# A change to a kernel

A Trainium2 kernel in raw Bass. Each change is traced through the code before it is run; then its result is given, and at the end why.

## The inputs

From the reference program:

~~~python
D_MODEL = 1024
BATCH = 1
SEQ = 512
DEPTH = 1
N_META = 16
D_MIX = D_MODEL
HEAD_DIM = 64
D_ATTN = D_MIX // 2
N_ATTN_HEADS = D_ATTN // HEAD_DIM
D_CONV = D_MIX - D_ATTN
N_CONV_GROUPS = D_CONV // HEAD_DIM
CONV_WIDTH = 3
D_FF = 4 * D_MODEL
Q_BLOCK = 128
EPS = 1e-5
NEG_INF = -1e30
D_IN_PROJ = 3 * D_ATTN + N_ATTN_HEADS + 3 * D_CONV
DEPTH_2 = 2
N_A_LAYERS = DEPTH_2 // 2
N_B_LAYERS = DEPTH_2 - N_A_LAYERS
PLE_DIM = 256
SSM_DIM = D_MODEL
SSM_GROUP_DIM = 16
SSM_GROUPS = SSM_DIM // SSM_GROUP_DIM
SSM_STATE = 64
SSM_CHUNK = 128
N_HEADS = 8
REL_BUCKETS = 32
REL_MAX_EXACT = REL_BUCKETS // 2
REL_MAX_DIST = 128
D_FF_2 = 2816
NEG_INF_2 = -1e30
EPS_2 = 1e-6
_drawn_inputs = setup_inputs
def setup_inputs(seed=0):
    out = dict(first_inputs(seed))
    for name, value in second_inputs(seed + 1).items():
        if name != "x":
            out[name + "_2"] = value
    return out
def setup_inputs(seed=0):
    import zlib
    import numpy as np
    out = dict(_drawn_inputs(seed))
    spreads = {}
    factors = {'out_norm_g': 3.296,
     'norm_mlp_g': 3.592,
     'ssm_norm_2': 5.74,
     'ssm_lambda_re_2': 64.0,
     'k_norm_2': 5.32,
     'attn_norm_2': 4.479,
     'q_norm_2': 3.967,
     'lambda_q1_2': 3.354,
     'lambda_k1_2': 6.48,
     'lambda_k2_2': 7.095,
     'ffn_conv_b_2': 2.773,
     'ple_norm_2': 5.587,
     'subln_2': 3.409}
    for name, (base, spread) in spreads.items():
        noise = np.random.default_rng([zlib.crc32(name.encode()), seed]).standard_normal(out[name].shape)
        drawn = base * np.exp(spread * noise) if base else spread * noise
        out[name] = __import__('jax').numpy.asarray(drawn.astype(out[name].dtype))
    for name, factor in factors.items():
        out[name] = (out[name] * factor).astype(out[name].dtype)
    return out
~~~

## The kernel

This version passes the check below. Parts that the changes do not touch are left out, as marked.

~~~python
from contextlib import ExitStack
import numpy as np
import concourse.bass as bass
from concourse import mybir
F32 = mybir.dt.float32
F32R = mybir.dt.float32r
BF16 = mybir.dt.bfloat16
ACT = mybir.ActivationFunctionType
ALU = mybir.AluOpType
AX_X = mybir.AxisListType.X
P = 128
D = 1024
KT = D // P
SEQ = 512
META = 16
TOK = META + SEQ
HALF = TOK // 2
HD = 64
# ... lines 19 to 67 left out
        self.sem, self.base, self.i, self.rate = sem, 0, 0, 0
    def did(self, ins):
        ins.then_inc(self.sem, 1)
        self.base += 1
        return self.base + self.rate * self.i
# ... lines 73 to 88 left out
def build(nc, A, out, ctx):
    def sb(name, shape, dt=F32, c=ctx):
        return c.enter_context(nc.sbuf_tensor(name, shape, dt))
    def sem(name):
        return ctx.enter_context(nc.semaphore(name))
# ... lines 94 to 133 left out
    eps5 = sb("eps5", [P, 1])
# ... lines 135 to 141 left out
    rt = sb("rt", [P, TOK])
# ... lines 143 to 154 left out
    with ExitStack() as c:
        qk1_lo = sb("qk1_lo", [P, 8, TOK], F32R, c)
        o1 = sb("o1", [P, 4, 4, 2, HD + 1], F32, c)
    with ExitStack() as c:
        qkvb = sb("qkvb", [P, 16, TOK], F32, c)
        k1_hi = sb("k1_hi", [P, 4, TOK], F32R, c)
        v1 = sb("v1", [P, 4, 4, 2, HD + 1], F32, c)
        v1m = sb("v1m", [HD, 4, 2, HD + 1], F32, c)
        with ExitStack() as cc:
            ptm = sb("ptm", [HD, 2, P], F32, cc)
# ... lines 165 to 183 left out
        ev = sb("ev", [P, 2, 2048], F32, c)
        cp = sb("cp", [P, 3, 1280], F32, c)
        v_l = sb("v_l", [P, 2, 4, P], F32, c)
        t_l = sb("t_l", [P, 2, 4, P], F32, c)
        x_s = sb("x_s", [P, 2, 4, P + 1], F32, c)
        m4 = sb("m4", [P, 2, 4, P], F32, c)
        st_u = sb("st_u", [P, 2, SEQ], F32, c)
        d_mat = sb("d_mat", [32, 2, 4, 32], F32, c)
        rstd_f = sb("rstd_f", [P, SEQ], F32, c)
    with ExitStack() as c:
        with ExitStack() as cc:
            o1_hi = sb("o1_hi", [P, 4, SEQ], F32R, cc)
        q_tok = sb("q_tok", [P, 2, 4, SEQ], F32, c)
        with ExitStack() as cc:
            o1_lo = sb("o1_lo", [P, 4, SEQ], F32R, cc)
        k_tok = sb("k_tok", [P, 2, 4, SEQ], F32, c)
        v_tok = sb("v_tok", [P, 4, KT * P], F32, c)
        bias0 = sb("bias0", [P, SEQ], F32, c)
        bias1 = sb("bias1", [P, SEQ], F32, c)
        with ExitStack() as cc:
            pt2a = sb("pt2a", [P, SEQ], F32, cc)
        tab = sb("tab", [8, 640], F32, c)
    with ExitStack() as c:
        with ExitStack() as cc:
            pp = sb("pp", [P, 8, SEQ], F32, cc)
        a2_hi = sb("a2_hi", [P, KT, SEQ], F32R, c)
        a2_lo = sb("a2_lo", [P, KT, SEQ], F32R, c)
        p_raw = sb("p_raw", [P, 2, SEQ], F32, c)
        p_hi = sb("p_hi", [P, 2, SEQ], F32R, c)
        p_lo = sb("p_lo", [P, 2, SEQ], F32R, c)
    V_B = [ev[:, b, 1024:2048].rearrange("p (k q j g c) -> p k q j g c", k=2, q=4, j=4, g=2) for b in range(2)]
    C_P = [cp[:, b, :].rearrange("p (k q j g c) -> p k q j g c", k=2, q=4, j=5, g=2) for b in range(3)]
    mix_ev = nc.dram_tensor("mix_ev", (8, P, 2048), F32, kind="Internal").ap()
    mix_cp = nc.dram_tensor("mix_cp", (8, P, 1280), F32, kind="Internal").ap()
    onehot = t1.rearrange("p a b -> p (a b)")[0:33, 0:640]
    fall = nc.dram_tensor("fall", (8, FALL), F32, kind="Internal").ap()
    scratch = nc.dram_tensor("scratch", (8, 640), F32, kind="Internal").ap()
    ps = ctx.enter_context(nc.psum_tensor("ps", [P, 8, SEQ], F32))
    consts_in = sem("consts_in")
    first_in = sem("first_in")
    ones_in = sem("ones_in")
    h_in = [sem(f"h_in{k}") for k in range(4)]
    raw_in = [sem(f"raw_in{k}") for k in range(2)]
    hi_ok = sem("hi_ok")
    lo_ok = sem("lo_ok")
    unit_mm = sem("unit_mm")
    unit_ev = sem("unit_ev")
    h_fin = sem("h_fin")
    sq_ok = sem("sq_ok")
    sum_ok = sem("sum_ok")
    gain_ok = sem("gain_ok")
    stat_mm = sem("stat_mm")
    xhi_ok = sem("xhi_ok")
    xlo_ok = sem("xlo_ok")
    rt_ok = sem("rt_ok")
    rstd_ok = sem("rstd_ok")
    consts_ok = sem("consts_ok")
    wf_ok = sem("wf_ok")
    wflo_ok = sem("wflo_ok")
    f_mm = sem("f_mm")
    f_act = sem("f_act")
    f_ok = sem("f_ok")
    vt_mm = sem("vt_mm")
    q1_ok = sem("q1_ok")
    q1lo_ok = sem("q1lo_ok")
    v1_mm = sem("v1_mm")
    v1_ok = sem("v1_ok")
    fall_out = sem("fall_out")
    fall_in = [sem(f"fall_in{k}") for k in range(2)]
    spread_in = sem("spread_in")
    conv_ok = sem("conv_ok")
    s1_mm = sem("s1_mm")
    n1_ok = sem("n1_ok")
    x1_ok = sem("x1_ok")
    t1_mm = sem("t1_mm")
    t1_ok = sem("t1_ok")
    o1_mm = sem("o1_mm")
    km_ok = sem("km_ok")
    t1m_ok = sem("t1m_ok")
    o1_ok = sem("o1_ok")
    o1s_ok = sem("o1s_ok")
    o1d_ok = sem("o1d_ok")
    o1_rt = sem("o1_rt")
    c1_rt = sem("c1_rt")
    y1_ok = sem("y1_ok")
    y1_mm = sem("y1_mm")
    h1_hi = sem("h1_hi")
    h1_lo = sem("h1_lo")
    c1_sq = sem("c1_sq")
    c1_mm = sem("c1_mm")
    c1_inv = sem("c1_inv")
    c1_b = sem("c1_b")
    c1_y = sem("c1_y")
    c1_hi = sem("c1_hi")
    c1_lo = sem("c1_lo")
    s_mm = sem("s_mm")
    nb_ok = sem("nb_ok")
    exp_ok = sem("exp_ok")
    nrm_ok = sem("nrm_ok")
    pt_mm = sem("pt_mm")
    pt_ok = sem("pt_ok")
    pv_mm = sem("pv_mm")
    pg_mm = sem("pg_mm")
    qn_c = sem("qn_c")
    qn_s = sem("qn_s")
    qn_rt = sem("qn_rt")
    qn_y = sem("qn_y")
    tr_mm = sem("tr_mm")
    qk_ev = sem("qk_ev")
    o_hi = sem("o_hi")
    o_ev = sem("o_ev")
    od_ok = sem("od_ok")
    os_ok = sem("os_ok")
    ov_ok = sem("ov_ok")
    or_ok = sem("or_ok")
    oy_ok = sem("oy_ok")
    oa_ok = sem("oa_ok")
    pp_mm = sem("pp_mm")
    pp_ev = sem("pp_ev")
    wo_mm = sem("wo_mm")
    wo_ev = sem("wo_ev")
    lam_ok = sem("lam_ok")
    ay_ok = sem("ay_ok")
    ahi_ok = sem("ahi_ok")
    alo_ok = sem("alo_ok")
    dve_did = sem("dve_did")
    act_did = sem("act_did")
    pool_did = sem("pool_did")
    pool = Count(pool_did)
    dve = Count(dve_did)
    act = Count(act_did)
    ut_a = sem("ut_a")
    ut_p = sem("ut_p")
    par_v = sem("par_v")
    par_a = sem("par_a")
    bc_in = sem("bc_in")
    den_ok = sem("den_ok")
    inv_ok = sem("inv_ok")
    dt_ok = sem("dt_ok")
    pads_ok = sem("pads_ok")
    e_out = sem("e_out")
    vb_out = sem("vb_out")
    cp_out = sem("cp_out")
    rot_in = [sem(f"rot_in{k}") for k in range(2)]
    vb_in = [sem(f"vb_in{k}") for k in range(2)]
    cp_in = [sem(f"cp_in{k}") for k in range(3)]
    m4_ok = sem("m4_ok")
    vb_mm = sem("vb_mm")
    g_mm = sem("g_mm")
    vl_ok = sem("vl_ok")
    tl_ok = sem("tl_ok")
    v_mm = sem("v_mm")
    v_ev = sem("v_ev")
    xs_ok = sem("xs_ok")
    y_mm = sem("y_mm")
    dm_ok = sem("dm_ok")
    ge_ok = sem("ge_ok")
    un_a = sem("un_a")
    un_p = sem("un_p")
    g_hi = sem("g_hi")
    g_lo = sem("g_lo")
    sig_ok = sem("sig_ok")
    c0_ok = sem("c0_ok")
    cg_ok = sem("cg_ok")
    gel_ok = sem("gel_ok")
    p_in = sem("p_in")
# ... lines 350 to 393 left out
    def products(e, u, bank, hi, lo, k0=0, kt=KT, w0=0, ready=None):
# ... lines 395 to 447 left out
    def square_act(e, n, m, scale=1.0):
        src = h[:, m, REAL]
        if m == 0:
            e.wait_ge(stat_mm, 7 + STEP[n] if n != 2 else 7 + STEP[1])
            e.activation(SUM_AT[n], src, ACT.Square, scale=scale).then_inc(sq_ok, 1)
        else:
            k = sum_no(n, m)
            ge(e, sum_ok, k - 1)
            e.activation(sq[:, k % 2, 0:SEQ], src, ACT.Square, scale=scale).then_inc(sq_ok, 1)
# ... lines 457 to 471 left out
    def x_act(e, n, m, gain, cols=SEQ, hi=x_hi):
        src = h[:, m, TOK - cols:TOK]
        scale = vec(gain, m) if gain else gain_fs[:, m:m + 1]
        e.activation(hi[:, m, 0:cols], src, ACT.Copy, scale=scale).then_inc(xhi_ok, 1)
    def x_dve(e, xn, m, gain, cols=SEQ, hi=x_hi, lo=x_lo):
        src = h[:, m, TOK - cols:TOK]
        scale = vec(gain, m) if gain else gain_fs[:, m:m + 1]
        e.wait_ge(xhi_ok, 8 * xn + m + 1)
        e.scalar_tensor_tensor(lo[:, m, 0:cols], src, scale, hi[:, m, 0:cols], ALU.mult,
                               ALU.subtract).then_inc(xlo_ok, 1)
    def root_act(e, n, eps, cols=SEQ):
        e.wait_ge(stat_mm, 8 + STEP[n])
        ge(e, rstd_ok, STEP[n])
        if cols > SEQ:
            o, i = halves(rt[:, :]), ps[:, 4:6, 0:HALF]
        else:
            o, i = rt[:, 0:cols], ps[:, STAT.get(n, 4), 0:cols]
        e.activation(o, i, ACT.Sqrt, bias=eps[:, 0:1], scale=1.0 / D).then_inc(rt_ok, 1)
    def root_dve(e, n, cols=SEQ):
        e.wait_ge(rt_ok, STEP[n] + 1)
        to = rstd_f[:, :] if n == 2 else rstd[:, 0:cols]
        e.reciprocal(to, rt[:, 0:cols]).then_inc(rstd_ok, 1)
# ... lines 494 to 510 left out
    def wide_dve(e, u, to, scale=None):
# ... lines 512 to 514 left out
        if scale:
            e.scalar_tensor_tensor(halves(to), at, scale, halves(rstd[:, :]), ALU.mult, ALU.mult).then_inc(unit_ev, 1)
# ... lines 517 to 541 left out
    def f_scalar(e):
        e.wait_ge(f_ok, 1)
        n = act.did(e.activation(t0[0:8, 1, :], t0[0:8, 0, :], ACT.Abs))
        e.wait_ge(act_did, n)
        n = act.did(e.activation(t1[0:8, 0, :], t0[0:8, 1, :], ACT.Exp, scale=-1.0))
        e.wait_ge(act_did, n)
        e.activation(t1[0:8, 1, :], t1[0:8, 0, :], ACT.Ln, bias=1.0).then_inc(f_act, 1)
# ... lines 549 to 601 left out
    def values1_act(e, p):
        e.wait_ge(v1_mm, p + 1)
        e.activation(v1[:, p, :, :, 0:HD], ps[:, 5 + p % 2, :].rearrange("p (j h c) -> p j h c", j=4, h=2),
                     ACT.Copy).then_inc(v1_ok, 1)
        for hh in range(2):
            r = slice(32 * hh, 32 * hh + META)
            e.activation(v1m[r, p, hh, 0:HD], ps[r, 7, p * P + HD * hh:p * P + HD * hh + HD], ACT.Copy).then_inc(v1_ok, 1)
# ... lines 609 to 614 left out
    def meta1_at(g):
        return ps[0:HD, 7 if g < 10 else 4, 256 + P * (g % 2):256 + P * (g % 2) + P]
# ... lines 617 to 621 left out
    def out1_pe(e, m, order, first=True, last=True):
        u = Unit(U_OUT1 + m)
        if first:
            e.wait_ge(lo_ok, u.n(1))
            e.wait_ge(unit_ev, u.n(-3))
        for k in order:
            w = slice(k * P, (k + 1) * P)
            if m == 0:
                e.wait_ge(c1_lo if k >= 4 else h1_lo, k % 4 + 1)
            for n, (wt, x) in enumerate(((w_hi, a_hi), (w_hi, a_lo), (w_lo, a_hi))):
                ins = e.matmul(ps[:, u.slot, :], wt[:, u.slot, w], x[:, k, :], start=(first and k == order[0] and n == 0),
                               stop=(last and k == order[-1] and n == 2))
        if last:
            ins.then_inc(unit_mm, 1)
    def attention1(e, who):
        def pe_scores(g):
# ... lines 638 to 643 left out
            r = [slice(HD * hh, HD * hh + HD) for hh in range(2)]
# ... lines 645 to 683 left out
                    turned = ps[:, 5 + hh, j * P:(j + 1) * P]
                    if g < BARE:
                        e.transpose(turned, real_at(g, hh, j), ident[:, :])
                    else:
                        e.matmul(turned, real_at(g, hh, j), ident[:, :], start=True, stop=True)
            for hh in range(2):
                last = e.matmul(meta1_at(g)[32 * hh:32 * hh + 32, :], metas_at(g, hh), ident[:, :], start=True, stop=True)
            last.then_inc(t1_mm, 1)
        def pe_pv(g):
            p, qt, sl = g // 4, g % 4, g % 2
            e.wait_ge(t1_ok, g + 1)
            e.wait_ge(t1m_ok, g + 2 if g + 1 < 10 else g + 1)
            ge(e, o1_ok, g)
            e.matmul(ps[:, 7, 0:2 * HD + 2], ptm[:, sl, :], v1m[:, p, :, :].rearrange("k h c -> k (h c)"),
                     start=True, stop=False)
            for hh in range(2):
                for j in range(qt + 1):
                    last = e.matmul(ps[:, 7, 65 * hh:65 * hh + 65], pt[:, sl, hh, j * P:(j + 1) * P], v1[:, p, j, hh, :],
                                    start=False, stop=(hh == 1 and j == qt))
            last.then_inc(o1_mm, 1)
        def pe_conv_sum(m):
            e.wait_ge(c1_sq, m + 1)
            if m == 0:
                e.wait_ge(unit_ev, 24)
            e.matmul(ps[0:16, 3, :], win[:, 15 - 2 * m:31 - 2 * m], sq4[:, m, :], start=(m == 0),
                     stop=(m == 3)).then_inc(c1_mm, 1)
        def pe_conv_spread(m):
            if m == 0:
                e.wait_ge(spread_in, 16)
                e.wait_ge(c1_inv, 1)
            ge(e, c1_y, m)
            e.matmul(ps[:, 3, :], spread1[:, m * P:(m + 1) * P], rt[0:16, 0:SEQ], start=True, stop=True)\
                .then_inc(c1_b, 1)
        def pe_out(p):
            e.wait_ge(y1_ok, p + 1)
            if p == 0:
                e.wait_ge(t1_ok, 16)
                e.wait_ge(o1_ok, 16)
                e.wait_ge(c1_y, 4)
            for qt in range(4):
                last = e.transpose(ps[:, 4 + p, qt * P:(qt + 1) * P], y1_at(p)[:, qt, :], ident[:, :])
            last.then_inc(y1_mm, 1)
        def y1_at(p):
            return (t0, t1)[p // 2][:, p % 2, 0:SEQ].rearrange("p (q c) -> p q c", q=4)
        def dve_top(g):
            p, qt = g // 4, g % 4
            N, k = META + (qt + 1) * P, 2 * (g % 3)
            e.wait_ge(s1_mm, g + 1)
            if g == 0:
                e.wait_ge(f_ok, 3)
            if qt == 0:
                e.wait_ge(fall_in[p % 2], 16 * (p // 2 + 1))
            if g >= 3:
                e.wait_ge(t1_mm, g - 2)
            for hh in range(2):
                lo = 0 if meta_first(g, hh) else META
                e.tensor_tensor_reduce(S1[g % 3][:, hh, 0:N], score1_at(g, hh), (fall0, fall1)[p % 2][:, hh, lo:lo + N],
                                       -1.0, 3e38, ALU.add, ALU.min, small[:, 1, k + hh:k + hh + 1]).then_inc(n1_ok, 1)
        def dve_metas():
            for hh in range(2):
                r, m = slice(HD * hh, HD * hh + HD), slice(META * hh, META * hh + META)
                e.tensor_copy(km[r, 0, :, m], k1_hi[r, :, 0:META]).then_inc(km_ok, 1)
                e.tensor_copy(km[r, 1, :, m], qk1_lo[r, 4:8, 0:META]).then_inc(km_ok, 1)
        def dve_turn(g):
            e.wait_ge(t1_mm, g + 1)
            ge(e, o1_mm, g - 1)
            e.tensor_copy(ptm[:, g % 2, :], meta1_at(g)).then_inc(t1m_ok, 1)
        def dve_sums(g):
            p, qt = g // 4, g % 4
            e.wait_ge(o1_mm, g + 1)
            e.tensor_copy(o1[:, p, qt, :, :], ps[:, 7, 0:130].rearrange("p (h c) -> p h c", h=2)).then_inc(o1_ok, 1)
            if qt == 3:
                o = o1[:, p, :, :, 0:HD]
                e.wait_ge(o1_ok, g + 1)
                e.wait_ge(conv_ok, CONVS[g])
                q = sq[:, 1, 0:SEQ].rearrange("p (q h c) -> p q h c", q=4, h=2)
                n = dve.did(e.tensor_tensor(q, o, o, ALU.mult))
                e.wait_ge(dve_did, n)
                e.reduce_sum(o1_sum[:, 0, 8 * p:8 * p + 8].rearrange("p (q h) -> p q h", q=4), q, AX_X)\
                    .then_inc(o1s_ok, 1)
                e.wait_ge(o1s_ok, p + 1)
        def act_conv_root():
            e.wait_ge(c1_mm, 4)
            n = act.did(e.activation(rt[0:16, 0:SEQ], ps[0:16, 3, :], ACT.Ln, bias=eps5[0:16, 0:1], scale=1.0 / HD))
            e.wait_ge(act_did, n)
            e.activation(rt[0:16, 0:SEQ], rt[0:16, 0:SEQ], ACT.Exp, scale=-0.5).then_inc(c1_rt, 1)
        def dve_conv_inverse():
            guess, t = rt[0:16, 0:SEQ], rstd[0:16, 0:SEQ]
            e.wait_ge(c1_mm, 4)
            n = dve.did(e.tensor_scalar(t, ps[0:16, 3, :], -0.5 / HD, -0.5e-5, ALU.mult, ALU.add))
            e.wait_ge(dve_did, n)
            e.wait_ge(c1_rt, 1)
            n = dve.did(e.tensor_tensor(t, t, guess, ALU.mult))
            e.wait_ge(dve_did, n)
            n = dve.did(e.tensor_tensor(t, t, guess, ALU.mult))
            e.wait_ge(dve_did, n)
            e.scalar_tensor_tensor(guess, t, 1.5, guess, ALU.add, ALU.mult).then_inc(c1_inv, 1)
        def dve_conv_scale(m):
            e.wait_ge(c1_b, m + 1)
            y = qkvb[:, 12 + m, REAL]
            e.scalar_tensor_tensor(y, y, vec("out_norm", 4 + m), ps[:, 3, :], ALU.mult,
                                   ALU.mult).then_inc(c1_y, 1)
        def dve_conv_lo(m):
            e.wait_ge(c1_hi, m + 1)
            e.wait_ge(c1_y, m + 1)
            e.tensor_tensor(a_lo[:, 4 + m, :], qkvb[:, 12 + m, REAL], a_hi[:, 4 + m, :], ALU.subtract).then_inc(c1_lo, 1)
        def dve_roots_sum():
            l = o1[:, :, :, :, HD:HD + 1].rearrange("p a b h c -> p (a b h) c")
            s = [o1_sum[:, k, :].unsqueeze(2) for k in range(3)]
            e.wait_ge(o1s_ok, 4)
            n = dve.did(e.scalar_tensor_tensor(s[1], l, 1e-5, l, ALU.mult, ALU.mult))
            e.wait_ge(dve_did, n)
            e.scalar_tensor_tensor(s[2], s[0], 1.0 / HD, s[1], ALU.mult, ALU.add).then_inc(o1d_ok, 1)
        def dve_roots():
            s = [o1_sum[:, k, :].unsqueeze(2) for k in range(3)]
            e.wait_ge(o1_rt, 1)
            n = dve.did(e.reciprocal(s[1], s[0]))
            e.wait_ge(dve_did, n)
        def act_roots():
            e.wait_ge(o1d_ok, 1)
            e.activation(o1_sum[:, 0, :], o1_sum[:, 2, :], ACT.Sqrt).then_inc(o1_rt, 1)
        def dve_y(p):
            r = o1_sum[:, 1, 8 * p:8 * p + 8].rearrange("p (q h) -> p q h", q=4).unsqueeze(3).to_broadcast([P, 4, 2, HD])
            e.tensor_tensor(y1_at(p).rearrange("p q (h c) -> p q h c", h=2), o1[:, p, :, :, 0:HD], r, ALU.mult)\
                .then_inc(y1_ok, 1)
        def dve_lo(p):
            e.wait_ge(h1_hi, p + 1)
            e.scalar_tensor_tensor(a_lo[:, p, :], ps[:, 4 + p, :], vec("out_norm", p), a_hi[:, p, :], ALU.mult,
                                   ALU.subtract).then_inc(h1_lo, 1)
        def act_exp(g):
            N, k = META + (g % 4 + 1) * P, 2 * (g % 3)
            for hh in range(2):
                e.wait_ge(n1_ok, 2 * g + hh + 1)
                s = S1[g % 3][:, hh, 0:N]
                e.activation(s, s, ACT.Exp, bias=small[:, 1, k + hh:k + hh + 1], scale=-1.0).then_inc(x1_ok, 1)
        def act_turn(g):
            N = (g % 4 + 1) * P
            e.wait_ge(t1_mm, g + 1)
            ge(e, o1_mm, g - 1)
            e.activation(pt[:, g % 2, :, 0:N], ps[:, 5:7, 0:N], ACT.Copy).then_inc(t1_ok, 1)
        def act_conv_square(m):
            e.wait_ge(unit_mm, 24)
            e.wait_ge(conv_ok, m + 1)
            e.activation(sq4[:, m, :], qkvb[:, 12 + m, REAL], ACT.Square).then_inc(c1_sq, 1)
        def act_conv_hi(m):
            e.wait_ge(c1_y, m + 1)
            if m == 0:
                e.wait_ge(n1_ok, 32)
            e.activation(a_hi[:, 4 + m, :], qkvb[:, 12 + m, REAL], ACT.Copy).then_inc(c1_hi, 1)
        def act_hi(p):
            e.wait_ge(y1_mm, p + 1)
            e.activation(a_hi[:, p, :], ps[:, 4 + p, :], ACT.Copy, scale=vec("out_norm", p)).then_inc(h1_hi, 1)
        for i in range(16 + 3):
            if who == "pe":
                if i < 16:
# ... lines 839 to 859 stand in the diff
                if i == 0:
                    e.memset(km[:, :, :, :].bitcast(F32), 0.0).then_inc(km_ok, 1)
                    e.wait_ge(km_ok, 1)
                if i == 1:
                    dve_metas()
                if 2 <= i < 18:
# ... lines 866 to 873 stand in the diff
                if i < 14:
                    split_ahead(e, Unit(12 + i), split_lo)
                if i < 4:
                    wide_dve(e, Unit(12 + i), qkvb[:, 12 + i, :])
                elif i < 12:
                    conv_unit_dve(e, (i - 4) // 2, i % 2 == 0)
# ... lines 880 to 886 stand in the diff
                    dve_conv_lo(0)
                    dve_conv_lo(1)
                if i in (5, 7, 9):
                    conv_dve(e, (i - 4) // 2)
            else:
                if i == 0:
# ... lines 893 to 900 stand in the diff
                    split_ahead(e, Unit(12 + i), split_hi)
# ... lines 902 to 912 stand in the diff
            out1_pe(e, 3, (4, 5, 6, 7), last=False)
            for p in range(4):
                pe_out(p)
            for m in range(4):
                out1_pe(e, m, (0, 1, 2, 3), first=False)
        elif who == "act":
            act_roots()
            for p in range(4):
                act_hi(p)
        else:
            dve_roots_sum()
            dve_roots()
            for p in range(4):
                dve_y(p)
            for p in range(4):
                dve_lo(p)
    def relu2_dve(e, u, s):
        e.wait_ge(unit_mm, u.n(1))
        k = s % 2
        e.tensor_tensor(t0[:, k, 0:SEQ], ps[:, u.slot, :], rstd[:, 0:SEQ], ALU.mult).then_inc(unit_ev, 1)
        ge(e, alo_ok, 8 * u.i + s - 1)
        e.wait_ge(unit_ev, u.n(1))
        e.scalar_tensor_tensor(t1[:, k, 0:SEQ], t0[:, k, 0:SEQ], 0.0, t0[:, k, 0:SEQ], ALU.max, ALU.mult)\
            .then_inc(ay_ok, 1)
    def hidden_hi(e, n, m):
        e.wait_ge(ay_ok, n + 1)
        e.activation(a_hi[:, m, :], t1[:, m % 2, 0:SEQ], ACT.Copy).then_inc(ahi_ok, 1)
    def hidden_lo(e, n, m):
        e.wait_ge(ahi_ok, n + 1)
        e.tensor_tensor(a_lo[:, m, :], t1[:, m % 2, 0:SEQ], a_hi[:, m, :], ALU.subtract).then_inc(alo_ok, 1)
    def add_dve(e, u, m, final=False):
        e.wait_ge(unit_mm, u.n(1))
        e.wait_ge(unit_ev, u.n())
        i = e.tensor_tensor(h[:, m, REAL], h[:, m, REAL], ps[:, u.slot, :], ALU.add)
        i.then_inc(unit_ev, 1)
    def units(e, u0, trips, body, first=0, cycle=4, counts=None, rate=0):
        for i in range(first):
            for s in range(cycle):
                body(Unit(u0 + s, i, cycle), s)
        if trips > first:
            with e.Fori(first, trips) as i:
                if counts:
                    counts.loop(i, rate, first)
                for s in range(cycle):
                    body(Unit(u0 + s, i, cycle), s)
            if counts:
                counts.leave(trips, first)
    def spread_at(m, q, j):
        src = st_u[32 * q:32 * q + 32, m % 2, j * P:(j + 1) * P].unsqueeze(1)
        return u_t[32 * j:32 * j + 32, 4 * m + q:4 * m + q + 1, :], src
    def cmul(e, n, out_r, out_i, a, b, tmp, sign=1):
        ar, ai = a
        br, bi = b
        ta, tb, tc, td = tmp
        n.did(e.tensor_tensor(ta, ar, br, ALU.mult))
        n.did(e.tensor_tensor(tb, ai, bi, ALU.mult))
        n.did(e.tensor_tensor(tc, ar, bi, ALU.mult))
        k = n.did(e.tensor_tensor(td, ai, br, ALU.mult))
        e.wait_ge(n.sem, k)
        n.did(e.tensor_tensor(out_r, ta, tb, ALU.subtract if sign > 0 else ALU.add))
        k = n.did(e.tensor_tensor(out_i, tc, td, ALU.add if sign > 0 else ALU.subtract))
        e.wait_ge(n.sem, k)
    S = lambda k: state[:, k, :]
    T4 = lambda w: [t[:, s, 0:w] for t in (t0, t1) for s in range(2)]
    V_DT, V_MAG, V_TH, V_K, V_R, V_SH, V_SIN, V_COS, V_AR, V_AI, V_FR, V_FI, V_M4, V_T, V_W, V_Z = range(16)
    def system_dve(e):
        e.wait_ge(den_ok, 1)
        e.reciprocal(S(V_Z), S(V_T)).then_inc(inv_ok, 1)
    def system_pool(e):
        lr = vecs[:, COL["lam_re"]:COL["lam_re"] + 32]
        li = vecs[:, COL["lam_im"]:COL["lam_im"] + 32]
        def do(ins):
            e.wait_ge(pool_did, pool.did(ins))
        tt = lambda o, a, b, op: do(e.tensor_tensor(o, a, b, op))
        ts = lambda o, a, x, y, op0, op1: do(e.tensor_scalar(o, a, x, y, op0, op1))
        e.wait_ge(first_in, 16)
        tt(S(V_T), lr, lr, ALU.mult)
        tt(S(V_W), li, li, ALU.mult)
        e.tensor_tensor(S(V_T), S(V_T), S(V_W), ALU.add).then_inc(den_ok, 1)
        e.wait_ge(dt_ok, 1)
# ... lines 993 to 1082 left out
    def matrices_pool(e, m):
        pr_ = slice(4 * m, 4 * m + 4)
        for dst, src, pw, n, to, out_ok in ((v_b0, bb, pw_dn, 4, mix_ev[m, :, 1024:2048], vb_out),
# ... lines 1086 to 1097 left out
            for g in range(2):
                r = slice(HD * g, HD * g + HD)
# ... lines 1100 to 1142 left out
        last = e.matmul(ps[0:32, 6, :].rearrange("p (q c) -> p q c", q=4)[:, :, 0:32], ident[0:32, 0:32],
                        d_mat[:, b, :, :], start=False, stop=True)
# ... lines 1145 to 1252 left out
    def up_act(e, layer, g, p0, u, s, norm=None):
# ... lines 1254 to 1266 left out
        e.activation(t1[:, s % 2, 0:SEQ], t0[:, s % 2, 2:SEQ + 2], ACT.Identity, bias=vec(f"ffn_b{layer}", c),
                     scale=vec(f"ffn_w{layer}", 88 + c)).then_inc(c0_ok, 1)
# ... lines 1269 to 1395 left out
    def side(e, who, layer, u0, n, after=None, lag=0, then=None):
# ... lines 1397 to 1481 left out
    def token_root_act(e):
        e.wait_ge(stat_mm, 8 + STEP[6])
        e.wait_ge(rstd_ok, STEP[6])
        e.activation(rt[:, 0:4], ps[:, 5, 0:4], ACT.Sqrt, bias=eps6[:, 0:1], scale=1.0 / D).then_inc(rt_ok, 1)
    def token_root_dve(e):
        e.wait_ge(rt_ok, STEP[6] + 1)
        e.reciprocal(rstd[:, 0:4], rt[:, 0:4]).then_inc(rstd_ok, 1)
# ... lines 1489 to 1523 left out
    def group_act(e, g, tb):
# ... lines 1525 to 1531 left out
        ins = e.activation(group_store(g, tb), src, ACT.Copy, scale=r)
        if g in NORMED:
# ... lines 1534 to 1536 left out
            ins = e.activation(sq[:, k % 2, 0:SEQ], src, ACT.Square, scale=r)
        ins.then_inc(unit_ev, 1)
    def head_sums_dve(e, g, tb):
        k = 4 * NORMED[g] + tb
        e.wait_ge(unit_ev, U_Q + 4 * g + tb + 1)
        e.reduce_sum(state[:, 3 * NORMED[g], 8 * tb:8 * tb + 8],
                     sq[:, k % 2, 0:SEQ].rearrange("p (g c) -> p g c", c=HD), AX_X).then_inc(qn_s, 1)
    def head_roots_act(e, g):
        r = 3 * NORMED[g]
        e.wait_ge(qn_s, 4 * NORMED[g] + 4)
        if g == 4:
            n = act.did(e.activation(state[:, r + 1, :], state[:, r, :], ACT.Ln, bias=eps6[:, 0:1], scale=1.0 / HD))
            e.wait_ge(act_did, n)
            e.activation(state[:, r + 1, :], state[:, r + 1, :], ACT.Exp, scale=-0.5).then_inc(qn_rt, 1)
            return
        e.activation(state[:, r + 1, :], state[:, r, :], ACT.Sqrt, bias=eps6[:, 0:1], scale=1.0 / HD).then_inc(qn_rt, 1)
# ... lines 1553 to 1558 left out
    def head_scales_dve(e, g):
        r = 3 * NORMED[g]
        e.wait_ge(qn_rt, NORMED[g] + 1)
        if g == 4:
            n = dve.did(e.tensor_scalar(state[:, r, :], state[:, r, :], -0.5 / HD, -0.5e-6, ALU.mult, ALU.add))
# ... lines 1564 to 1568 left out
        for tb in range(4):
            y = group_store(g, tb).rearrange("p (g c) -> p g c", c=HD)
            e.tensor_tensor(y, y, state[:, r + 2, 8 * tb:8 * tb + 8].unsqueeze(2).to_broadcast([P, 8, HD]), ALU.mult)\
# ... lines 1572 to 1602 left out
    def turn_act(e, kind, p):
        hi, lo, src, gain = turn_at(kind, p)
        e.wait_ge(tr_mm, TURN[kind, p] + 1)
        if kind == "o":
            e.activation(hi, src, ACT.Copy, scale=gain).then_inc(o_hi, 1)
        else:
            e.activation(hi, src, ACT.Copy, scale=gain).then_inc(qk_ev, 1)
# ... lines 1610 to 1613 left out
    def o_held(p):
        return (rt[:, 0:SEQ], rstd[:, META:TOK])[p % 2].rearrange("p (q c) -> p q c", q=4)
# ... lines 1616 to 1723 left out
    def attention2(e, who):
# ... lines 1725 to 1730 left out
        def pe_scores(g):
# ... lines 1732 to 1737 left out
            for c in range(2):
                r = slice(HD * c, HD * c + HD)
# ... lines 1740 to 1801 left out
        def act_exp(g):
            p, qt, N = step(g)
            t, k = ST[g % 3], 2 * (g % 3)
            for c in range(2):
                e.wait_ge(nb_ok, 2 * g + c + 1)
                e.activation(t[:, c, 0:N], t[:, c, 0:N], ACT.Exp, bias=small[:, 1, k + c:k + c + 1], scale=-1.0,
# ... lines 1808 to 1820 left out
        def act_root(p):
            r = slice(4 * p, 4 * p + 4)
            e.wait_ge(ov_ok, p + 1)
            n = act.did(e.activation(state[:, 14, r], state[:, 13, r], ACT.Ln))
            e.wait_ge(act_did, n)
            e.activation(state[:, 14, r], state[:, 14, r], ACT.Exp, scale=-0.5).then_inc(or_ok, 1)
# ... lines 1827 to 1939 left out
    def _(e):
        e.memset(eps5[:, :], 1e-5).then_inc(consts_ok, 1)
# ... lines 1942 to 1953 left out
        e.memset(v1[:, :, :, :, HD:HD + 1], 1.0).then_inc(consts_ok, 1)
        e.memset(v1m[:, :, :, :], 0.0).then_inc(consts_ok, 1)
        e.wait_ge(consts_ok, 7)
        for hh in range(2):
            e.memset(v1m[32 * hh:32 * hh + META, :, hh, HD:HD + 1], 1.0).then_inc(consts_ok, 1)
# ... lines 1959 to 2031 left out
    def _(e):
# ... lines 2033 to 2041 left out
        root_act(e, 0, eps5, TOK)
# ... lines 2043 to 2046 left out
        for i in range(12):
# ... lines 2048 to 2054 left out
            if i == 10:
                values1_act(e, 0)
                e.wait_ge(par_v, 2)
                e.activation(S(V_COS), S(V_R), ACT.Sin, scale=0.5).then_inc(par_a, 1)
# ... lines 2059 to 2069 left out
        def ff(u, s):
            split_ahead(e, u, split_hi)
            if s == 0 and isinstance(u.i, int) and u.i == 0:
                root_act(e, 1, eps5)
# ... lines 2074 to 2090 left out
        for i in range(KT + 2):
            if i < KT:
                u = Unit(U_SSM + i)
                if i == 0:
                    root_act(e, 3, eps_f)
                    root_act(e, 2, eps5)
# ... lines 2097 to 2141 left out
    def _(e):
# ... lines 2143 to 2146 left out
        e.tensor_scalar(gain_q[:, :], vec("q_norm"), HD ** -0.5, None, ALU.mult).then_inc(gain_ok, 1)
# ... lines 2148 to 2154 left out
        for t in range(12):
            split_ahead(e, Unit(t), split_lo)
            wide_dve(e, Unit(t), qkvb[:, t, :], HD ** -0.5 if t < 4 else None)
# ... lines 2158 to 2264 left out
    def _(e):
# ... lines 2266 to 2278 left out
        for m in range(4, KT):
            out1_pe(e, m, (4, 5, 6, 7, 0, 1, 2, 3))
# ... lines 2281 to 2324 left out
def lay_out(x):
# ... lines 2326 to 2336 left out
    for n in ("k_norm", "q_norm"):
        put(n, np.tile(np.asarray(x[n + "_2"], f).reshape(1, HD), (1, 2)).T)
# ... lines 2339 to 2347 left out
    put("log_dt", cols(np.repeat(np.asarray(x["ssm_log_dt_2"], f).reshape(-1), HD)))
    dsk = np.asarray(x["ssm_d_2"], f).reshape(32, 32).T
    put("ssm_d", np.tile(dsk, (4, 1)))
    put("lambdas", np.stack([np.asarray(x[n + "_2"], f).reshape(HD) for n in
                             ("lambda_q1", "lambda_k1", "lambda_q2", "lambda_k2")], 1), HD)
# ... lines 2353 to 2398 left out
    win[:HD, 15] = win[HD:, 16] = 1
    win[:, 32 + 15:32 + 17] = 1
    return {
        "wstream": W.reshape(NU * P, 8 * P), "xT": np.ascontiguousarray(hx.T.reshape(8, P, TOK).transpose(1, 0, 2)),
        "vecs": V, "ones": np.ones((P, P), f), "ident": eye, "flip": np.ascontiguousarray(eye[::-1]), "win": win,
        "spread": np.kron(np.eye(16), np.ones((1, HD))).astype(f),
# ... lines 2405 to 2423 left out
~~~

## The check

Each version is built for the chip and then run in the instruction-level simulator with its race detector on. The run must end, and the outputs must be finite and agree with the reference within bounds. A version can fail by a data race, a semaphore race, a deadlock, NaN or inf, wrong values, a read of memory that it has not written, or a refusal by the build. The simulator fills memory that was never written with NaN and refuses most reads of bytes that still belong to an earlier tile.

## Change 1, to the kernel above

~~~diff
--- before.py
+++ after.py
@@ -839,21 +839,25 @@
                     pe_scores(i)
                 if i == 0:
                     values1_pe(e, 3)
-                if i == 13:
-                    for m in range(4):
-                        pe_conv_sum(m)
                 if 2 <= i < 18:
                     pe_turn(i - 2)
-                if i in (14, 15):
-                    pe_conv_spread(2 * (i - 14))
+                if i in (15, 16):
+                    pe_conv_spread(2 * i - 29)
                 if i < 12:
                     wide_pe(e, Unit(12 + i))
-                if i >= 16:
+                if i >= 17:
                     out1_pe(e, i - 16, (4, 5, 6, 7), last=False)
                 if i >= 3:
                     pe_pv(i - 3)
                 if i in (14, 15):
-                    pe_conv_spread(2 * (i - 14) + 1)
+                    pe_conv_spread(2 * (i - 14))
+                if i == 16:
+                    out1_pe(e, 0, (4, 5, 6, 7), last=False)
+                if i == 12:
+                    for m in range(3):
+                        pe_conv_sum(m)
+                if i == 13:
+                    pe_conv_sum(3)
             elif who == "dve":
                 if i < 16:
                     dve_top(i)
@@ -866,8 +870,8 @@
                     dve_turn(i - 2)
                 if i == 12:
                     conv_dve(e, 3)
-                if i in (14, 15):
-                    dve_conv_scale(2 * (i - 14))
+                if i in (15, 16):
+                    dve_conv_scale(2 * i - 29)
                 if i == 16:
                     dve_conv_lo(2)
                     dve_conv_lo(3)
@@ -880,7 +884,7 @@
                 if i >= 3:
                     dve_sums(i - 3)
                 if i in (14, 15):
-                    dve_conv_scale(2 * (i - 14) + 1)
+                    dve_conv_scale(2 * (i - 14))
                 if i == 13:
                     dve_conv_inverse()
                 if i == 15:
@@ -893,8 +897,13 @@
                     e.preload_act_table_set("natural_log_exp_and_others")
                     values1_act(e, 2)
                     values1_act(e, 3)
-                if i == 13:
+                if i == 12:
+                    for m in range(3):
+                        act_conv_square(m)
+                if i == 14:
                     act_conv_root()
+                if i == 16:
+                    act_conv_hi(2)
                 if i < 16:
                     act_exp(i)
                 if i < 14:
@@ -902,11 +911,12 @@
                 if 2 <= i < 18:
                     act_turn(i - 2)
                 if i == 12:
-                    for m in range(4):
-                        act_conv_square(m)
-                if i in (15, 16):
-                    act_conv_hi(2 * (i - 15))
-                    act_conv_hi(2 * (i - 15) + 1)
+                    act_conv_square(3)
+                if i == 15:
+                    act_conv_hi(0)
+                    act_conv_hi(1)
+                if i == 16:
+                    act_conv_hi(3)
                 if i == 17:
                     act.did(e.activation(small[:, 3, 6:7], eps5[:, :], ACT.Sqrt))
         if who == "pe":
~~~

### Trace

1. The diff, hunk by hunk.
   - PE: `pe_conv_sum(0..2)` moves to the end of i=12 and `pe_conv_sum(3)` to the end of i=13. The spreads go from 0,1 (i=14), 2,3 (i=15) to 0 (end of 14), 1 (mid 15), 2 (end of 15), 3 (mid 16). `out1_pe(0)` moves to the end of i=16. These touch PSUM bank 3, sq4, win, c1_sq, c1_mm, c1_b, c1_y, c1_lo.
   - DVE, two hunks: `dve_conv_scale` becomes 0 (end of 14), 1 (mid 15), 2 (end of 15), 3 (mid 16). It touches qkvb rows 12..15, bank 3 and c1_y.
   - ACT: squares 0..2 go to the head of i=12, square 3 stays late in i=12, `act_conv_root` moves from 13 to 14, and `act_conv_hi(2)` moves to the head of i=16.

2. Indices. `2 * i - 29` at i=15,16 gives 1,3, and `2 * (i - 14)` at i=14,15 gives 0,2. In issue order both PE and DVE run 0,1,2,3, so `ge(e, c1_y, m)` and `c1_b, m + 1` keep their meaning. The sums run 0,1,2,3 with `start=(m == 0)` and `stop=(m == 3)`. For out1_pe, i=16 gives m=0, i=17 gives 1, i=18 gives 2, and m=3 follows the loop. No call is lost or doubled.

3. Squares at the head of ACT i=12. Can they hang? `e.wait_ge(unit_mm, 24)` needs unit 23, which PE issues at i=11. `conv_ok` 1..3 come from DVE at i=5,7,9. Neither producer stands behind ACT i=12: pe_turn(9) at PE i=11 depends on exponentials of step 9, and pe_pv(8) on act_turn(8), which is ACT i=10. Square 3 needs `conv_ok` 4 from `conv_dve(e, 3)` at DVE i=12, after dve_top(12) and dve_turn(10). Those need scores(12) and pe_turn(10) of PE i=12, and `o1_mm` 9 from PE i=11. No cycle here.

4. Are the bytes of sq4 free that early? Its allocation is left out. Formerly act_turn(10) stood in front, so `t1_mm` 11 was implied as well; now only `unit_mm` 24 and the conv counts guard squares 0..2. If sq4 were a view of something pe_turn(10) reads, this would be a race. The printed lines show S1, pt and ptm as the attention buffers and do not show sq4 among them. The explicit wait for the last unit matmul fits the reuse of a unit operand. It remains a residual doubt.

5. The split accumulation in bank 3. Sums 0..2 are issued at the end of PE i=12, after `unit_ev` 24, so the unit results have been read. Then PE i=13 issues scores(13), turn(11) and pv(10) before sum 3. Could one of them clear the bits? The Trainium skill's PSUM page says a starting matmul clears only its own 2 KiB bank in the quadrants it writes. turn(11) writes banks 5, 6 and `meta1_at` bank 4; pv(10) writes bank 7. `score1_at` is left out. Were scores in bank 3, scores(15) would already have met the old spreads of i=14 there; nothing printed puts them there. Sum 3 therefore adds onto its group.

6. Root and inverse. PE i=13 ends with c1_mm 4. ACT reaches the root at the head of i=14, after act_exp(13) (dve_top(13), at the head of DVE i=13) and act_turn(11) (`t1_mm` 12 from PE i=13, `o1_mm` 10 from PE i=12). DVE, late in i=13, waits `c1_mm` 4 and then `c1_rt` 1. Does ACT need anything DVE issues after that point? act_exp(14) comes behind the root in ACT, and dve_top(14) behind the inverse in DVE, so the root needs neither. PE i=13 needs dve_turn(10) and dve_sums(9), both in DVE i=12. The chain closes: PE 13, ACT 14 head, DVE 13 tail.

7. ACT's Ln and DVE's `tensor_scalar` both read ps[0:16, 3, :] with only `c1_mm` 4 before them, so they may overlap. The PSUM page counts two engines reading one bank and quadrant as a collision on silicon. Was it ordered formerly? With the root at the head of ACT i=13 and the inverse at the end of DVE i=13, the inverse's predecessor dve_sums(10) needs pe_pv(10), which needs only ACT i=12's act_turn(10). Thus the same pair was unordered in a version stated to pass. The change neither makes nor removes it, so it is no new failure of this check. The write after it is guarded: spread(0) waits `c1_inv` 1, which follows both reads, since the inverse itself waits `c1_rt`.

8. Spreads and scales, by hand.
   - End of PE i=14: spread(0), c1_b 1. End of DVE i=14: scale(0), c1_y 1, after dve_sums(11), whose `o1_mm` 12 comes from pv(11), ahead of spread(0).
   - PE i=15: after turn(13), spread(1) waits c1_y 1. DVE i=15 runs scale(1) after dve_turn(13). pv(12) needs act_turn(12), dve_turn(12), dve_sums(11): all from iteration 14. Spread(2) waits c1_y 2, which scale(1) gave. DVE dve_sums(12) needs pv(12), then scale(2) needs c1_b 3.
   - PE i=16: spread(3) after turn(14) waits c1_y 3, from the end of DVE i=15. DVE i=16 runs scale(3) before `dve_conv_lo(2)`.
   Each of spread(1) to spread(3) waits for the previous reader of bank 3 through c1_y.

9. High and low parts. ACT i=15: hi(0) waits c1_y 1 and `n1_ok` 32 from dve_top(15); hi(1) waits c1_y 2. After scale(2), DVE i=15 runs lo(0), lo(1) on c1_hi 1, 2. At the head of ACT i=16, hi(2) waits c1_y 3, which scale(2) issues before lo(0): no cycle. hi(3), after act_turn(14) (`t1_mm` 15, `o1_mm` 13), waits c1_y 4. DVE i=16 runs scale(3), lo(2), lo(3), then dve_sums(13). lo(3) waits for hi(3), whose needs are turn(14), pv(12) and scale(3), all earlier. The counts match.

   Does hi(2) write a_hi[:, 6, :] too soon? It now precedes act_turn(14), but hi(0) and hi(1) already write the neighbouring rows before that, and the consumers of row 6 wait on c1_lo. The aliases of a_hi are left out.

10. `out1_pe(0)` at the end of PE i=16. It waits c1_lo 1..4, and lo(2), lo(3) need spread(3), now earlier in the same PE iteration. Had out1_pe(0) stayed ahead of pv(13), lo(3) would still not need pv(13); placed last, pv(13) and DVE's dve_sums(13) are freer still. At i=17, pv(14) needs act_turn(14), dve_turn(14) and dve_sums(13), none waiting on out1_pe(1). For the slot's bank, the first matmul waits c1_lo 1, which follows hi(0)'s `n1_ok` 32, so the last scores have been read. Bank 3, if m=3 takes slot 3, follows c1_lo 4 and thus c1_y 4.

11. The epilogue: pe_out(0) waits `c1_y` 4, t1_ok 16 and o1_ok 16, all still reached. The `act.did` counts follow ACT's emission order, so moving the root renumbers consistently. No operand shape, engine or allocation is new.

12. Weighing. Orders, counts and waits all close. The riskiest new access is spread(3) into bank 3 at PE i=16, closed by `ge(e, c1_y, m)` with scale(2) at the end of DVE i=15. Doubt rests on the unseen placement of sq4 and of the scores. The forecast is that the version should pass.

Verdict before the run: it passes the check (chance of passing: 87 in 100).

### Result

The version failed with a data race.

~~~text
PsumBankConflict: PSUM bank conflict (core 0): Activation READ(ps) and the earlier DVE READ(ps) both use PSUM bank 3, partitions 0-31, and nothing orders them: the earlier instruction is DVE instruction #188 and engine Activation is only synchronized with DVE instructions through #184.
Prior Instruction I-4954 : DVE TensorScalarPtr wait:S[c1_mm]>=4 out=[dt.float32@rstd_set:[[528, 16], [1, 512]]] in=[dt.float32@ps_set+1536:[[4096, 16], [1, 512]], -0.0078125, -0.000005] op0=AluOpType.mult reverse0=False op1=AluOpType.add reverse1=False apply_transpose=False is_tensor_scalar_addr=False is_scalar_tensor_tensor=False is_tensor_tensor_scan=False negate_second_output=False  update:S[dve_did]++1
Current Instruction I-1761 : ACT Activation wait:S[c1_mm]>=4 out=[dt.float32@rt_set:[[528, 16], [1, 512]]] in=[dt.float32@ps_set+1536:[[4096, 16], [1, 512]], dt.float32@eps5_set:[[1, 16], [1, 1]], 0.015625, 0] func=ActivationFunctionType.Ln  update:S[act_did]++1
~~~

## Trying a fix

The message pairs DVE's `tensor_scalar` in `dve_conv_inverse` (#188) with ACT's Ln in `act_conv_root`. Both read PSUM bank 3, partitions 0-15, after only `c1_mm` 4; ACT is synchronized with DVE through #184. DVE's `c1_rt` wait stands behind its read.

Step 7 saw the pair but wrongly called it unordered before the change. Formerly the root stood ahead of ACT's `split_ahead(..., split_hi)` at i=13, and DVE's matching `split_lo` precedes the inverse. That low half likely waited for the high half, ordering Ln first. Moving `act_conv_root` to i=14 puts it behind that split.

A repair must order the reads. Taking the existing `c1_rt` wait before `tensor_scalar` does so and keeps the root at i=14. Other printed PSUM reader pairs, such as `act_hi` and `dve_lo`, have their wait.

~~~diff
--- before.py
+++ after.py
@@ -771,7 +771,7 @@
             guess, t = rt[0:16, 0:SEQ], rstd[0:16, 0:SEQ]
             e.wait_ge(c1_mm, 4)
+            e.wait_ge(c1_rt, 1)
             n = dve.did(e.tensor_scalar(t, ps[0:16, 3, :], -0.5 / HD, -0.5e-5, ALU.mult, ALU.add))
             e.wait_ge(dve_did, n)
-            e.wait_ge(c1_rt, 1)
             n = dve.did(e.tensor_tensor(t, t, guess, ALU.mult))
             e.wait_ge(dve_did, n)
~~~

`c1_rt` is raised by Exp, which waits through `act_did` for Ln, so the DVE read follows ACT's. No count changes. The wait cannot close a new cycle: DVE already waited there before issuing anything but `tensor_scalar`, whose `dve_did` increment ACT's root does not need. The later bank 3 write still waits for `c1_inv`. What remains is a hidden second race in the moved spreads or high parts, whose aliases are partly left out; passing is likely. Chance of passing: 87 in 100.

The patched version passed the check.

The run confirms that the patched version passes; it was not run on a chip. The patch cures the fault but adds more order than the two reads need: `c1_rt` comes from Exp, so `tensor_scalar` can no longer overlap Exp. The rest of the change stays. "Other printed PSUM reader pairs" goes too far: `act_turn` and `dve_turn` share `t1_mm` and are kept apart by banks. The earlier order through `split_ahead` is a guess at left-out lines.

## Why change 1 failed

The PSUM page of the Trainium skill supplies the rule: two engines may not access one bank and quadrant at once, reads against reads included. A shared `c1_mm` 4 puts both reads after the sums and gives no order between them. Before the change, the split calls of i=13 very likely supplied that order. A chip would be exposed too: the page measured this pairing raising `PSUM_COLLISION`, mostly with wrong data.

The trace in hindsight. Step 7 had the exact pair, then dropped it: "Thus the same pair was unordered in a version stated to pass." It checked only dve_sums(10) among the Ln's possible ties to DVE, and passed over the `split_ahead` calls of i=13 on both engines, which are printed with their `i < 14` guards although the body is not. The two printed `c1_mm` waits do not order the pair, so the pass under the race detector was a sign that some other order existed, and that order should have been looked for. Step 7's conclusion that the change "neither makes nor removes it, so it is no new failure of this check" is therefore false, and so is step 12's "Orders, counts and waits all close."

To carry over. When an instruction moves, list the increments on its engine that it now comes after and the waits that it now comes before, since any of these may have ordered its accesses against another engine's by accident. Accesses by two different engines to one PSUM bank and quadrant, two reads included, need an order between them, which may be direct or run through other waits.
